# A change to a kernel

A Trainium2 kernel in Tile. Each change is traced through the code before it is run; then its result is given, and at the end why.

## The inputs

From the reference program:

~~~python
D_MODEL = 1024
BATCH = 1
SEQ = 256
DEPTH = 2
HEAD_DIM = 128
HEADS_PER_GROUP = 4
ATT_GROUPS = ((128, 1), (512, 4), (2048, 16))
N_GROUPS = len(ATT_GROUPS)
ATT_WIDTH = N_GROUPS * HEADS_PER_GROUP * HEAD_DIM
ATT_OUT = HEADS_PER_GROUP * HEAD_DIM
ROPE_DIM = HEAD_DIM // 4
ROPE_THETA = 500000.0
NEG_INF = -1e30
HYENA_WIDTH = D_MODEL
HYENA_ORDER = 2
SHORT_CONV = 3
FILTER_EMB = 33
FILTER_HIDDEN = 64
FILTER_INIT_SCALE = 0.05
DECAY_TARGET = 1e-2
FAST_DECAY_PCT = 0.3
SLOW_DECAY_PCT = 1.5
IN_WIDTH = 3 * ATT_WIDTH + 3 * HYENA_WIDTH
N_BRANCH = 2
D_FF = ((8 * D_MODEL // 3 + 255) // 256) * 256
RMS_EPS = 1e-6
kernel_name = "hybrid_dilated_attn_hyena_block"
_drawn_inputs = setup_inputs
def setup_inputs(seed: int = 0) -> dict:
    key = jax.random.key(seed)
    ks = jax.random.split(key, 24)
    def nrm(k, shape, scale):
        return jax.random.normal(k, shape, jnp.float32) * scale
    def gain(k):
        return 1.0 + nrm(k, (DEPTH, D_MODEL), 0.05)
    return {
        "x": nrm(ks[0], (BATCH, SEQ, D_MODEL), 1.0),
        "norm_mix_pre": gain(ks[1]),
        "norm_mix_post": gain(ks[2]),
        "norm_ffn_pre": gain(ks[3]),
        "norm_ffn_post": gain(ks[4]),
        "w_in": nrm(ks[5], (DEPTH, D_MODEL, IN_WIDTH), D_MODEL ** -0.5),
        "conv_w": nrm(ks[6], (DEPTH, SHORT_CONV, 3 * HYENA_WIDTH), SHORT_CONV ** -0.5),
        "conv_b": nrm(ks[7], (DEPTH, 3 * HYENA_WIDTH), 0.02),
        "filt_w1": nrm(ks[8], (DEPTH, FILTER_EMB, FILTER_HIDDEN), FILTER_EMB ** -0.5),
        "filt_b1": nrm(ks[9], (DEPTH, FILTER_HIDDEN), 0.02),
        "filt_freq1": 1.0 + nrm(ks[10], (DEPTH, FILTER_HIDDEN), 0.1),
        "filt_w2": nrm(ks[11], (DEPTH, FILTER_HIDDEN, FILTER_HIDDEN), FILTER_HIDDEN ** -0.5),
        "filt_b2": nrm(ks[12], (DEPTH, FILTER_HIDDEN), 0.02),
        "filt_freq2": 1.0 + nrm(ks[13], (DEPTH, FILTER_HIDDEN), 0.1),
        "filt_w3": nrm(ks[14], (DEPTH, FILTER_HIDDEN, 2 * HYENA_ORDER * HYENA_WIDTH),
                       FILTER_HIDDEN ** -0.5 * FILTER_INIT_SCALE),
        "hyena_bias": nrm(ks[15], (DEPTH, HYENA_ORDER, HYENA_WIDTH), 1.0),
        "w_o_attn": nrm(ks[16], (DEPTH, ATT_OUT, D_MODEL), ATT_OUT ** -0.5),
        "w_o_hyena": nrm(ks[17], (DEPTH, HYENA_WIDTH, D_MODEL), HYENA_WIDTH ** -0.5),
        "w_gate": nrm(ks[18], (DEPTH, D_MODEL, N_BRANCH * D_MODEL), D_MODEL ** -0.5),
        "b_gate": nrm(ks[19], (DEPTH, N_BRANCH * D_MODEL), 0.02),
        "w_out": nrm(ks[20], (DEPTH, D_MODEL, D_MODEL), D_MODEL ** -0.5),
        "w_gate_up": nrm(ks[21], (DEPTH, D_MODEL, 2 * D_FF), D_MODEL ** -0.5),
        "w_down": nrm(ks[22], (DEPTH, D_FF, D_MODEL), D_FF ** -0.5),
    }
def setup_inputs(seed=0):
    import zlib
    import numpy as np
    out = dict(_drawn_inputs(seed))
    spreads = {}
    factors = {'filt_b1': 6.18, 'filt_b2': 6.686, 'filt_freq2': 2.792, 'b_gate': 5.531}
    for name, (base, spread) in spreads.items():
        noise = np.random.default_rng([zlib.crc32(name.encode()), seed]).standard_normal(out[name].shape)
        drawn = base * np.exp(spread * noise) if base else spread * noise
        out[name] = __import__('jax').numpy.asarray(drawn.astype(out[name].dtype))
    for name, factor in factors.items():
        out[name] = (out[name] * factor).astype(out[name].dtype)
    return out
~~~

## The kernel

This version passes the check below.

~~~python
import math
import numpy as np
import concourse.bass as bass
from concourse import mybir
from concourse.masks import make_identity
F32 = mybir.dt.float32
F32R = mybir.dt.float32r
BF16 = mybir.dt.bfloat16
AF = mybir.ActivationFunctionType
OP = mybir.AluOpType
PSUM = bass.MemoryType.PSUM
P = 128
D = 1024
L = 256
DEPTH = 2
KT = D // P
D_FF = 2816
NF = D_FF // P
SCALE = 128 ** -0.5
EPS = 1e-6
MAGIC = 1.5 * 2.0 ** 23
POOL_LO = 5
PC_H, PC_G, PC_OH, PC_OA, PC_OUT, PC_GU, PC_DN = 0, 24, 40, 48, 52, 60, 104
N_PIECES = 126
def trunk(tc, nc, a, out):
    import contextlib
    from collections import deque
    es = contextlib.ExitStack()
    with es:
        es.enter_context(tc.manual_schedule(engines={mybir.EngineType.PE}))
        pool = lambda name, bufs=1, **kw: es.enter_context(tc.tile_pool(name=name, bufs=bufs, **kw))
        cst = pool("cst")
        wp = pool("wp")
        big = pool("big")
        sm = pool("sm")
        ps = pool("ps", space=PSUM)
        def acc():
            return ps.tile([P, 512], F32, tag="ps", bufs=8, name="acc")
        pst = psm = acc
        def bigt(dt=F32, name="big"):
            return big.tile([P, 1024], dt, tag="big", bufs=17, name=name)
        def t512(name):
            return sm.tile([P, 512], F32, tag="t512", bufs=8, name=name)
        def r512(name):
            return sm.tile([P, 512], F32R, tag="r512", bufs=8, name=name)
        def f256(name, dt=F32):
            return sm.tile([P, L], dt, tag="f256", bufs=4, name=name)
        def s1(name):
            return sm.tile([P, 1], F32, tag="s1", bufs=12, name=name)
        def mm(o, lT, r, start, stop):
            nc.tensor.matmul(o, lT, r, start=start, stop=stop)
        def mm3(o, lh, ll, rh, rl, start, stop):
            mm(o, lh, rh, start, False)
            mm(o, lh, rl, False, False)
            mm(o, ll, rh, False, stop)
        def hi_of(o, i):
            nc.scalar.activation(o, i, AF.Copy)
        def lo_of(o, i, h, eng=None):
            (eng or nc.vector).tensor_tensor(o, i, h, op=OP.subtract)
        vtt = nc.vector.tensor_tensor
        ptt = nc.gpsimd.tensor_tensor
        stt = nc.vector.scalar_tensor_tensor
        active, queue = [], deque()
        def tick(most=2):
            while queue and len(active) < most:
                active.append(queue.popleft())
            for g in list(active):
                if next(g, "end") == "end":
                    active.remove(g)
        def drain():
            while active or queue:
                tick()
        TAIL = 6
        START = 6
        def order():
            for l in range(DEPTH):
                for p in range(24):
                    yield a["wq"][l, p], 768, "big" if p in (2, 4) else "wp"
                for p in range(PC_H, PC_OH):
                    yield a["wa"][l, p], 1024, "wp"
                for p in range(24, 48):
                    yield a["wq"][l, p], 768, "wp"
                for p in range(PC_OH, N_PIECES):
                    k = p - PC_OUT
                    w = "big" if 2 <= k < 5 or (l == 1 and 16 <= p - PC_DN < 19) else "wp"
                    yield a["wa"][l, p], 1024, w
        source = order()
        ready = deque()
        count = [0]
        def prefetch():
            nxt = next(source, None)
            if nxt is None:
                return
            src, n, where = nxt
            raw = wp.tile([P, 1024], F32, tag="raw", bufs=3, name="raw")
            nc.sync.dma_start(raw[:, :n], src)
            if where == "big":
                h, lo = bigt(F32R, name="whi"), bigt(F32R, name="wlo")
            else:
                h = wp.tile([P, 1024], F32R, tag="hi", bufs=5, name="whi")
                lo = wp.tile([P, 1024], F32R, tag="lo", bufs=5, name="wlo")
            hi_of(h[:, :n], raw[:, :n])
            count[0] += 1
            lo_of(lo[:, :n], raw[:, :n], h[:, :n], nc.gpsimd if POOL_LO and count[0] % POOL_LO == 0 else None)
            ready.append((h, lo))
        def piece():
            while len(ready) < 3:
                n = len(ready)
                prefetch()
                if len(ready) == n:
                    break
            return ready.popleft()
        X = [cst.tile([P, D], F32, name=f"X{i}") for i in range(2)]
        for i in range(2):
            nc.sync.dma_start(X[i], a["x"][i * P:(i + 1) * P, :])
        ident = cst.tile([P, P], F32, name="ident")
        make_identity(nc, ident)
        mh = cst.tile([P, 1], F32, name="mh")
        nc.vector.memset(mh, -0.5)
        rope = cst.tile([P, 2, 2, 96], F32, name="rope")
        mask = cst.tile([P, 2, 512], F32, name="mask")
        cw = cst.tile([P, DEPTH, 24, 4], F32, name="cw")
        bgt = cst.tile([P, DEPTH, 16], F32, name="bgt")
        fpar = cst.tile([P, DEPTH, 4], F32, name="fpar")
        fw1 = cst.tile([33, DEPTH, 64], F32, name="fw1")
        fw2 = cst.tile([64, DEPTH, P], F32, name="fw2")
        zT = cst.tile([33, L], F32, name="zT")
        dft_h = cst.tile([P, 4, P], F32R, name="dft_h")
        dft_l = cst.tile([P, 4, P], F32R, name="dft_l")
        inv = cst.tile([P, 4, P], F32, name="inv")
        gst = [cst.tile([P, 2, P], F32R, name=f"gst{l}") for l in range(DEPTH)]
        def load_filter_consts():
            nc.sync.dma_start(zT, a["zT"])
            nc.sync.dma_start(fw1, a["fw1"])
            nc.sync.dma_start(fw2, a["fw2"])
            nc.sync.dma_start(fpar, a["fpar"])
            nc.sync.dma_start(bgt, a["bg"])
        def load_consts():
            nc.sync.dma_start(cw, a["cw"])
            nc.sync.dma_start(inv, a["dft"][:, 512:1024].rearrange("p (a b) -> p a b", a=4))
            t = t512("dftraw")
            nc.sync.dma_start(t, a["dft"][:, 0:512])
            hv, lv = (x[:, :, :].rearrange("p a b -> p (a b)") for x in (dft_h, dft_l))
            hi_of(hv, t)
            lo_of(lv, t, hv)
            nc.sync.dma_start(rope, a["rope"])
            nc.sync.dma_start(mask, a["mask"])
        def sine(o, pre, n, par, c0):
            arg = f256("arg")[:n]
            nc.vector.tensor_scalar(arg, pre, par[:n, c0:c0 + 1], par[:n, c0 + 1:c0 + 2], op0=OP.add, op1=OP.mult)
            k = f256("kk")[:n]
            nc.vector.tensor_scalar(k, arg, 1.0 / (2 * math.pi), MAGIC, op0=OP.mult, op1=OP.add)
            nc.vector.tensor_scalar(k, k, MAGIC, None, op0=OP.subtract)
            c1 = 6.28125
            c2 = math.floor((2 * math.pi - c1) * 2 ** 21) / 2 ** 21
            c3 = 2 * math.pi - c1 - c2
            for c in (c1, c2, c3):
                stt(arg, k, -c, arg, op0=OP.mult, op1=OP.add)
            nc.vector.tensor_scalar(arg, arg, math.pi, -math.pi, op0=OP.min, op1=OP.max)
            nc.scalar.activation(o, arg, AF.Sin)
        def filter_mlp(l):
            p1 = psm()
            mm(p1[:64, :L], fw1[:, l, :], zT, True, True)
            h1 = f256("h1")[:64]
            sine(h1, p1[:64, :L], 64, fpar[:, l, :], 0)
            yield
            yield
            yield
            p2 = psm()
            mm(p2[:, :L], fw2[:, l, :], h1, True, True)
            g = f256("g")
            sine(g, p2[:, :L], P, fpar[:, l, :], 2)
            gh = f256("gh", F32R)
            hi_of(gh, g)
            gv = gst[l][:, :, :].rearrange("p a b -> p (a b)")
            hi_of(gv[0:64], g[0:64])
            lo_of(gv[64:128], g[64:128], gh[64:128])
            yield
            yield
        def new_filter(l):
            K = [[[bigt(name=f"K{v}{j}{h}") for h in range(2)] for j in range(2)] for v in range(2)]
            fd = bigt(F32R, name="fd")
            def consts():
                t = t512("dftraw")
                nc.sync.dma_start(t, a["dft"][:, 1024:1536])
                hi_of(fd[:, 0:512], t)
                lo_of(fd[:, 512:1024], t, fd[:, 0:512])
                return
                yield
            return K, [consts()] + [filter_chunk(l, v, cc, K, fd) for cc in range(4) for v in range(2)]
        def filter_chunk(l, v, cc, K, fd):
            w = t512("w3")
            nc.sync.dma_start(w, a["w3"][l, v, cc])
            dec = sm.tile([P, 2, 256], F32, tag="dec", bufs=1, name="dec")
            nc.sync.dma_start(dec, a["dec"][cc])
            bb = sm.tile([P, 256], F32, tag="bb", bufs=1, name="bb")
            nc.sync.dma_start(bb, a["hyb"][l, v, cc * 256:(cc + 1) * 256].partition_broadcast(P))
            sd = t512("sd")
            ptt(sd[:, 0:256], w[:, 0:256], w[:, 256:512], op=OP.add)
            ptt(sd[:, 256:512], w[:, 0:256], w[:, 256:512], op=OP.subtract)
            sh, sl = r512("sh"), r512("sl")
            hi_of(sh, sd)
            lo_of(sl[:64], sd[:64], sh[:64], nc.gpsimd)
            yield
            yield
            Dh, Dl = [], []
            for e in range(2):
                h = psm()
                mm(h, gst[l][:, e, :], sh, True, False)
                mm(h, gst[l][0:64, e, :], sl[0:64], False, True)
                d = t512("dd")
                for q in range(2):
                    vtt(d[:, q * 256:(q + 1) * 256], h[:, q * 256:(q + 1) * 256], dec[:, e, :], op=OP.mult)
                dh, dl = r512("dh"), r512("dl")
                hi_of(dh, d)
                lo_of(dl, d, dh)
                Dh.append(dh)
                Dl.append(dl)
            yield
            yield
            hh, cq = cc // 2, cc % 2
            for s in range(2):
                z = psm()
                for e in range(2):
                    b = (2 * s + e) * P
                    mm3(z[:, e * 256:(e + 1) * 256], fd[:, b:b + P], fd[:, 512 + b:512 + b + P],
                        Dh[e][:, s * 256:(s + 1) * 256], Dl[e][:, s * 256:(s + 1) * 256], True, True)
                ev = f256("ev")
                if s == 0:
                    vtt(ev, z[:, 0:256], bb, op=OP.add)
                else:
                    nc.scalar.activation(ev, z[:, 0:256], AF.Copy)
                k0 = K[v][0][hh][:, cq * 512 + s * 256: cq * 512 + s * 256 + 256]
                k1 = K[v][1][hh][:, cq * 512 + s * 256: cq * 512 + s * 256 + 256]
                vtt(k0, z[:, 256:512], ev, op=OP.add)
                if s == 0:
                    vtt(k1, ev, z[:, 256:512], op=OP.subtract)
                else:
                    vtt(k1, z[:, 256:512], ev, op=OP.subtract)
            yield
        def gain(l, n):
            g = bigt(name="gain")
            nc.sync.dma_start(g, a["gains"][l, n].partition_broadcast(P))
            return g
        def rstd_of(halves):
            ss = sm.tile([P, 2], F32, tag="s2", bufs=4, name="ss")
            for h in range(2):
                jk = sm.tile([P, 512], BF16, tag="junk", bufs=1, name="jk")
                nc.scalar.activation(jk, halves[h], AF.Square, accum_out=ss[:, h:h + 1])
            v = s1("nv")
            ptt(v, ss[:, 0:1], ss[:, 1:2], op=OP.add)
            nc.gpsimd.tensor_scalar(v, v, 1.0 / D, EPS, op0=OP.mult, op1=OP.add)
            r = s1("nr")
            ptt(r, v, mh, op=OP.pow)
            return r
        HALF = [slice(0, 512), slice(512, 1024)]
        def post_norm(i, g, banks):
            with tc.high_priority():
                t = [t512("pn") for h in range(2)]
                for h in range(2):
                    vtt(t[h], banks[h], g[:, HALF[h]], op=OP.mult)
                r = rstd_of(banks)
                for h in range(2):
                    stt(X[i][:, HALF[h]], t[h], r, X[i][:, HALF[h]], op0=OP.mult, op1=OP.add)
        def pre_norm(i, g):
            with tc.high_priority():
                r = rstd_of([X[i][:, s] for s in HALF])
                u = bigt(name="u")
                for s in HALF:
                    stt(u[:, s], X[i][:, s], r, g[:, s], op0=OP.mult, op1=OP.mult)
            return u
        def to_cols(i, u, U):
            UH, UL = U
            with tc.high_priority():
                for h in range(2):
                    t = pst()
                    for q in range(4):
                        nc.tensor.transpose(t[:, q * P:(q + 1) * P], u[:, h * 512 + q * P: h * 512 + (q + 1) * P],
                                            ident)
                    uh = UH[:, i, 4 * h:4 * h + 4, :].rearrange("p a b -> p (a b)")
                    ul = UL[:, i, 4 * h:4 * h + 4, :].rearrange("p a b -> p (a b)")
                    hi_of(uh, t)
                    lo_of(ul, t, uh)
        def new_U():
            return (cst.tile([P, 2, KT, P], F32R, tag="UH", name="UH"),
                    cst.tile([P, 2, KT, P], F32R, tag="UL", name="UL"))
        def col_proj(U):
            UH, UL = U
            wh, wl = piece()
            o = acc()[:, :L]
            for k in range(KT):
                s = slice(k * P, (k + 1) * P)
                mm3(o, wh[:, s], wl[:, s], UH[:, :, k, :], UL[:, :, k, :], k == 0, k == KT - 1)
            return o
        def rows_of(U, o, i, pc, kk, n):
            UH, UL = U
            for k in range(2):
                kt = 2 * kk + k
                w = slice(k * n, (k + 1) * n)
                mm3(o[:, :n], UH[:, i, kt, :], UL[:, i, kt, :], pc[0][:, w], pc[1][:, w], kt == 0, kt == KT - 1)
        def row_proj(l, n, left, mid):
            banks = [[acc() for h in range(2)] for i in range(2)]
            def part(k, i, pc, lr, hs=(0, 1)):
                for h in hs:
                    mm3(banks[i][h], lr[0][:, i * P:(i + 1) * P], lr[1][:, i * P:(i + 1) * P],
                        pc[0][:, HALF[h]], pc[1][:, HALF[h]], k == 0, k == n - 1)
            held = []
            nt = mid[0]
            for k in range(n):
                pc, lr = piece(), left(k)
                part(k, 0, pc, lr)
                if k < n - nt:
                    part(k, 1, pc, lr)
                    tick()
                else:
                    held.append((k, pc, lr))
            g, g2 = gain(l, mid[1]), gain(*mid[2]) if mid[2] else None
            post_norm(0, g, banks[0])
            us = [pre_norm(0, g2)] if g2 else None
            for h in range(2):
                for k, pc, lr in held:
                    part(k, 1, pc, lr, (h,))
            post_norm(1, g, banks[1])
            if g2:
                us.append(pre_norm(1, g2))
            return us
        def ct(T, c, n=1):
            return T[c // 4][:, (c % 4) * L:(c % 4 + n) * L]
        def fold(z):
            f = z.rearrange("p c (r a) -> p c r a", r=4)[:, :, :, 0:32]
            b = z[:, :, ::-1].rearrange("p c (r a) -> p c r a", r=4)[:, :, :, 0:32]
            return f, b
        def conv(v, cc, z, xg, K):
            f, b = fold(z)
            eo = sm.tile([P, 2, 2, P], F32, tag="t512", bufs=8, name="eo")
            ptt(eo[:, 0].rearrange("p c (r a) -> p c r a", r=4), f, b, op=OP.add)
            ptt(eo[:, 1].rearrange("p c (r a) -> p c r a", r=4), f, b, op=OP.subtract)
            yield
            yield
            t = pst()
            for q in range(4):
                nc.tensor.transpose(t[:, q * P:(q + 1) * P], eo[:, q // 2, q % 2, :], ident)
            nh, nl = r512("nh"), r512("nl")
            hi_of(nh, t)
            lo_of(nl, t, nh)
            yield
            Y = []
            for j in range(2):
                zz = psm()
                for s in range(2):
                    mm3(zz[:, s * 256:(s + 1) * 256], dft_h[:, 2 * s + j, :], dft_l[:, 2 * s + j, :],
                        nh[:, s * 256:(s + 1) * 256], nl[:, s * 256:(s + 1) * 256], True, True)
                Kt = K[v][j][cc // 2][:, (cc % 2) * 512:(cc % 2) * 512 + 512]
                t1, t2 = t512("t1"), t512("t2")
                vtt(t1, zz, Kt, op=OP.mult)
                vtt(t2[:, 0:256], zz[:, 0:256], Kt[:, 256:512], op=OP.mult)
                vtt(t2[:, 256:512], zz[:, 256:512], Kt[:, 0:256], op=OP.mult)
                ptt(t1[:, 0:256], t1[:, 0:256], t1[:, 256:512], op=OP.subtract)
                ptt(t1[:, 256:512], t2[:, 0:256], t2[:, 256:512], op=OP.add)
                Y.append(t1)
            yield
            yield
            pq = psm()
            for c in range(2):
                for s in range(2):
                    w = slice(s * 256 + c * P, s * 256 + (c + 1) * P)
                    for j in range(2):
                        mm(pq[:, w], Y[j][:, w], inv[:, 2 * s + j, :], j == 0, j == 1)
            pe = f256("pe")
            nc.scalar.activation(pe, pq[:, 0:256], AF.Copy)
            ys = t512("ys")
            vtt(ys[:, 0:256], pq[:, 256:512], pe, op=OP.add)
            vtt(ys[:, 256:512], pe, pq[:, 256:512], op=OP.subtract)
            f, b = fold(xg)
            for q, w in enumerate((f, b)):
                ptt(w, w, ys[:, q * 256:(q + 1) * 256].rearrange("p (c r a) -> p c r a", c=2, r=4), op=OP.mult)
            yield
            yield
        def shortconv(l, y, u, c):
            w = [cw[:, l, c, q:q + 1] for q in range(4)]
            nc.scalar.activation(y, u, AF.Identity, bias=w[3], scale=w[1])
            stt(y[:, 64:256], u[:, 0:192], w[0], y[:, 64:256], op0=OP.mult, op1=OP.add)
            stt(y[:, 0:192], u[:, 64:256], w[2], y[:, 0:192], op0=OP.mult, op1=OP.add)
            stt(y[:, 1:64], u[:, 192:255], w[0], y[:, 1:64], op0=OP.mult, op1=OP.add)
            stt(y[:, 192:255], u[:, 1:64], w[2], y[:, 192:255], op0=OP.mult, op1=OP.add)
        def rotary(xq, i):
            xq = xq.rearrange("p (h d) -> p h d", d=P)
            x1, x2 = xq[:, :, 0:16], xq[:, :, 16:32]
            cs, sn = (rope[:, i, q, 0:48].rearrange("p (h d) -> p h d", d=16) for q in range(2))
            rt = sm.tile([P, 4, 48], F32, tag="rt", bufs=2, name="rt")
            v4 = [rt[:, q, :].rearrange("p (h d) -> p h d", d=16) for q in range(4)]
            ptt(v4[0], x1, cs, op=OP.mult)
            ptt(v4[1], x2, sn, op=OP.mult)
            ptt(v4[2], x2, cs, op=OP.mult)
            ptt(v4[3], x1, sn, op=OP.mult)
            ptt(x1, v4[0], v4[1], op=OP.subtract)
            ptt(x2, v4[2], v4[3], op=OP.add)
        def attend(s, qk, vt, OT):
            GG = [bigt(name="G") for _ in range(2)]
            G = [GG[0][:, 0:512], GG[0][:, 512:1024], GG[1][:, 0:512]]
            for g in range(3):
                t = pst()
                for q in range(4):
                    j, i = q // 2, q % 2
                    nc.tensor.transpose(t[:, q * P:(q + 1) * P], qk[i][:, j * 384 + g * P: j * 384 + (g + 1) * P],
                                        ident)
                if g < 2:
                    nc.scalar.activation(G[g], t, AF.Copy)
                else:
                    nc.vector.tensor_copy(G[g], t)
                if g:
                    yield
            S = bigt(name="S")
            for i in range(2):
                sp = psm()
                mm(sp[:, 0:256], G[0][:, i * P:(i + 1) * P], G[0][:, 256:512], True, True)
                for g in (1, 2):
                    mm(sp[:, P + g * P:2 * P + g * P], G[g][:, i * P:(i + 1) * P],
                       G[g][:, 256 + i * P:256 + (i + 1) * P], True, True)
                Si = S[:, HALF[i]]
                mx, nm, den, rd = s1("mx"), s1("nm"), s1("den"), s1("rd")
                nc.vector.tensor_tensor_reduce(out=Si, in0=sp, in1=mask[:, i, :], scale=1.0, scalar=-3.0e38,
                                               op0=OP.add, op1=OP.max, accum_out=mx)
                nc.gpsimd.tensor_scalar(nm, mx, -SCALE, None, op0=OP.mult)
                nc.scalar.activation(Si, Si, AF.Exp, bias=nm, scale=SCALE, accum_out=den)
                nc.vector.reciprocal(rd, den)
                nc.vector.tensor_scalar(Si, Si, rd, None, op0=OP.mult)
            yield
            yield
            yield
            PT = bigt(name="PT")
            for i in range(2):
                t = pst()
                for q in range(4):
                    nc.tensor.transpose(t[:, q * P:(q + 1) * P], S[:, i * 512 + q * P:i * 512 + (q + 1) * P], ident)
                if i:
                    nc.scalar.activation(PT[:, HALF[i]], t, AF.Copy)
                else:
                    nc.vector.tensor_copy(PT[:, HALF[i]], t)
            yield
            op = psm()
            for i in range(2):
                for b in range(4):
                    kt = b if b < 2 else i
                    g = 0 if b < 2 else b - 1
                    w = slice(kt * 384 + g * P, kt * 384 + (g + 1) * P)
                    mm(op[:, i * P:(i + 1) * P], vt[:, w], PT[:, i * 512 + b * P:i * 512 + (b + 1) * P], b == 0, b == 3)
            w = slice(s * L, (s + 1) * L)
            hi_of(OT[0][:, w], op[:, :L])
            lo_of(OT[1][:, w], op[:, :L], OT[0][:, w])
            yield
        def qkv_out(j, i, o, qk, vt):
            if j < 2:
                w = slice(j * 384, (j + 1) * 384)
                nc.scalar.activation(qk[i][:, w], o[:, :384], AF.Copy)
                rotary(qk[i][:, w], i)
            else:
                nc.scalar.activation(vt[:, i * 384:(i + 1) * 384], o[:, :384], AF.Copy)
        def mixer(l, us, K):
            U = new_U()
            qk = [bigt(name="qk") for i in range(2)]
            o = [[acc() for i in range(2)] for j in range(2)]
            pcs = []
            to_cols(0, us[0], U)
            for n in range(START):
                pcs.append(piece())
                rows_of(U, o[n // 4][0], 0, pcs[n], n % 4, 384)
            to_cols(1, us[1], U)
            for n in range(START):
                rows_of(U, o[n // 4][1], 1, pcs[n], n % 4, 384)
            for n in range(START, 8):
                pc = piece()
                for i in range(2):
                    rows_of(U, o[n // 4][i], i, pc, n % 4, 384)
            for j in range(2):
                for i in range(2):
                    qkv_out(j, i, o[j][i], qk, None)
            OT = bigt(F32R, name="OTH"), bigt(F32R, name="OTL")
            def slot(s, qk):
                vt = bigt(name="vt")
                for j in range(3) if s else (2,):
                    o = [acc() for i in range(2)]
                    for kk in range(4):
                        pc = piece()
                        for i in range(2):
                            rows_of(U, o[i], i, pc, kk, 384)
                        if kk < 3:
                            tick()
                    for i in range(2):
                        qkv_out(j, i, o[i], qk, vt)
                    tick()
                return attend(s, qk, vt, OT)
            queue.append(slot(0, qk))
            queue.append(slot(1, [bigt(name="qk") for i in range(2)]))
            X1 = [bigt(name="X1") for h in range(2)]
            X2 = [bigt(name="X2") for h in range(2)]
            for cc in range(4):
                hv = t512("hv")
                for T, c0 in ((None, 0), (X1, 8), (X2, 16)):
                    for q in range(2):
                        c = 2 * cc + q
                        shortconv(l, ct(T, c) if T else hv[:, q * L:(q + 1) * L], col_proj(U), c0 + c)
                        tick()
                x1c, x2c = (ct(T, 2 * cc, 2).rearrange("p (c n) -> p c n", c=2) for T in (X1, X2))
                hvc = hv[:, :].rearrange("p (c n) -> p c n", c=2)
                def both(cc=cc, hvc=hvc, x1c=x1c, x2c=x2c):
                    yield from conv(0, cc, hvc, x1c, K)
                    yield from conv(1, cc, x1c, x2c, K)
                queue.append(both())
            GT = [bigt(name="GT") for h in range(4)]
            for c in range(16):
                nc.scalar.activation(ct(GT, c), col_proj(U), AF.Sigmoid, bias=bgt[:, l, c:c + 1])
                tick()
            for s in (2, 3):
                att = slot(s, [bigt(name="qk") for i in range(2)])
                if s == 2:
                    drain()
                queue.append(att)
            ZH, ZL = [], []
            for h in range(2):
                zh, zl = bigt(F32R, name="zh"), bigt(F32R, name="zl")
                hi_of(zh, X2[h])
                lo_of(zl, X2[h], zh)
                ZH.append(zh)
                ZL.append(zl)
            for c in range(8):
                wh, wl = piece()
                o = acc()
                for k in range(KT):
                    s = slice(k * P, (k + 1) * P)
                    mm3(o[:, :L], wh[:, s], wl[:, s], ct(ZH, k), ct(ZL, k), k == 0, k == KT - 1)
                vtt(ct(GT, 8 + c), ct(GT, 8 + c), o[:, :L], op=OP.mult)
                tick()
            drain()
            MH = [bigt(F32R, name="MH") for h in range(2)]
            ML = [bigt(F32R, name="ML") for h in range(2)]
            for c in range(8):
                if c % 2 == 0:
                    wh, wl = piece()
                o = acc()
                for k in range(4):
                    s = slice((c % 2) * 512 + k * P, (c % 2) * 512 + (k + 1) * P)
                    mm3(o[:, :L], wh[:, s], wl[:, s], ct([OT[0]], k), ct([OT[1]], k), k == 0, k == 3)
                g0 = ct(GT, c)
                vtt(g0, g0, o[:, :L], op=OP.mult)
                vtt(g0, g0, ct(GT, 8 + c), op=OP.add)
                hi_of(ct(MH, c), g0)
                lo_of(ct(ML, c), g0, ct(MH, c))
            return row_proj(l, KT, lambda k: (ct(MH, k), ct(ML, k)), (TAIL, 1, (l, 2)))
        def ffn(l, us):
            U = new_U()
            HF = [bigt(name="HF") for f in range(6)]
            o = [acc() for i in range(2)]
            pcs = []
            hn = t512("hn")
            for i in range(2):
                to_cols(i, us[i], U)
                for n in range(4):
                    if i == 0:
                        pcs.append(piece())
                    rows_of(U, o[i], i, pcs[n], n, 512)
                sl = f256("silu")
                nc.scalar.activation(sl, o[i][:, 0:256], AF.Silu)
                vtt(hn[:, i * 256:(i + 1) * 256], o[i][:, 256:512], sl, op=OP.mult)
            def first():
                yield
                t = pst()
                for q in range(4):
                    f, i = q // 2, q % 2
                    nc.tensor.transpose(t[:, q * P:(q + 1) * P], hn[:, i * 256 + f * P:i * 256 + (f + 1) * P], ident)
                nc.scalar.activation(HF[0][:, 0:512], t, AF.Copy)
                yield
            queue.appendleft(first())
            for f in range(2, NF):
                oa, ob = col_proj(U), col_proj(U)
                sl = f256("silu")
                nc.scalar.activation(sl, oa, AF.Silu)
                vtt(ct(HF, f), ob, sl, op=OP.mult)
                tick()
            def left(f):
                hs = r512("hs")
                hi_of(hs[:, :L], ct(HF, f))
                lo_of(hs[:, L:], ct(HF, f), hs[:, :L])
                return hs[:, :L], hs[:, L:]
            return row_proj(l, NF, left, (3, 3, (l + 1, 0)) if l + 1 < DEPTH else (TAIL, 3, None))
        g = gain(0, 0)
        for _ in range(3):
            prefetch()
        load_filter_consts()
        us = [pre_norm(i, g) for i in range(2)]
        queue.extend(filter_mlp(l) for l in range(DEPTH))
        K, jobs = new_filter(0)
        queue.extend(jobs)
        load_consts()
        for l in range(DEPTH):
            us = mixer(l, us, K)
            if l + 1 < DEPTH:
                K, jobs = new_filter(l + 1)
                queue.extend(jobs)
            us = ffn(l, us)
        for i in range(2):
            nc.sync.dma_start(out[i * P:(i + 1) * P, :], X[i])
PERM = 4 * (np.arange(L) % 64) + np.arange(L) // 64
def _tables():
    c = {}
    inv = (np.float32(500000.0) ** (-np.arange(0, 32, 2, dtype=np.float32) / np.float32(32))).astype(np.float32)
    ang = PERM.astype(np.float32)[:, None] * inv[None, :]
    rope = np.stack([np.cos(ang), np.sin(ang)], 1).astype(np.float32)
    rope = np.tile(rope, (1, 1, 6)).reshape(2, P, 2, 96).transpose(1, 0, 2, 3)
    c["rope"] = np.ascontiguousarray(rope)
    mask = np.full((P, 2, 512), -1e30, np.float32)
    for i in range(2):
        tq = PERM[i * P:(i + 1) * P][:, None]
        ok0 = np.abs(tq - PERM[None, :]) <= 64
        tk = PERM[i * P:(i + 1) * P][None, :]
        ok1 = (tq % 4 == tk % 4) & (np.abs(tq - tk) <= 256)
        ok2 = (tq % 16 == tk % 16) & (np.abs(tq - tk) <= 1024)
        mask[:, i, :][np.concatenate([ok0, ok1, ok2], 1)] = 0.0
    c["mask"] = mask
    m = np.arange(P)
    n = 4 * (m % 32) + m // 32
    freq = 2 * np.pi * (np.arange(256) + 0.5) / 512
    fr = [freq[:P], freq[255 - m]]
    blocks = []
    for fn in (np.cos, np.sin):
        for j in range(2):
            blocks.append(fn((n[:, None] - 127.5) * fr[j][None, :]))
    for fn in (np.cos, np.sin):
        for j in range(2):
            blocks.append(fn(fr[j][:, None] * (n[None, :] - 127.5)) / 256)
    for fn in (np.cos, np.sin):
        for e in range(2):
            blocks.append(fn((2 * m[:, None] + e) * freq[None, :P]))
    c["dft"] = np.concatenate(blocks, 1).astype(np.float32)
    t = np.linspace(0.0, 1.0, L, dtype=np.float32)[:, None]
    w = (2.0 * np.pi * np.arange(L, dtype=np.float32)[:, None] / L).astype(np.float32)
    f = np.linspace(1e-4, 15, 16, dtype=np.float32)[None, :]
    z = np.concatenate([t, np.cos(f * w), -np.sin(f * w)], -1).astype(np.float32)
    eo = np.concatenate([np.arange(0, L, 2), np.arange(1, L, 2)])
    c["zT"] = np.ascontiguousarray(z[eo].T)
    deltas = np.linspace(math.log(1e-2) / 1.5, math.log(1e-2) / 0.3, D, dtype=np.float32)
    dec = np.exp(-t * np.abs(deltas)[None, :]).astype(np.float32)[eo]
    c["dec"] = np.ascontiguousarray(dec.reshape(2, P, 4, 256).transpose(2, 1, 0, 3))
    return c
def _col_pieces(w):
    k, n = w.shape
    return w.reshape(k // P, P, n // P, P).transpose(2, 1, 0, 3).reshape(n // P, P, k)
def _pack(i):
    d = _tables()
    d["x"] = np.ascontiguousarray(i["x"][0][PERM])
    d["gains"] = np.stack([i["norm_mix_pre"], i["norm_mix_post"], i["norm_ffn_pre"], i["norm_ffn_post"]], 1)
    wa = np.empty((DEPTH, N_PIECES, P, 1024), np.float32)
    wq = np.empty((DEPTH, 48, P, 768), np.float32)
    for l in range(DEPTH):
        win = i["w_in"][l]
        hv, x1, x2 = (_col_pieces(win[:, 4608 + q * D:4608 + (q + 1) * D]) for q in range(3))
        for cc in range(4):
            c = slice(2 * cc, 2 * cc + 2)
            wa[l, PC_H + 6 * cc:PC_H + 6 * cc + 6] = np.concatenate([hv[c], x1[c], x2[c]])
        wa[l, PC_G:PC_G + 16] = _col_pieces(i["w_gate"][l])
        wa[l, PC_OH:PC_OH + 8] = _col_pieces(i["w_o_hyena"][l])
        wa[l, PC_OA:PC_OA + 4] = _col_pieces(i["w_o_attn"][l]).reshape(4, 2, P, 512).transpose(0, 2, 1, 3).reshape(
            4, P, 1024)
        wa[l, PC_OUT:PC_OUT + 8] = i["w_out"][l].reshape(8, P, D)
        gu = i["w_gate_up"][l].reshape(D, 2, D_FF)
        wa[l, PC_GU:PC_GU + 4] = gu[:, :, :256].reshape(4, 2, P, 512).transpose(0, 2, 1, 3).reshape(4, P, 1024)
        for q in range(2):
            wa[l, PC_GU + 4 + q:PC_GU + 44:2] = _col_pieces(gu[:, q, 256:])
        wa[l, PC_DN:PC_DN + NF] = i["w_down"][l].reshape(NF, P, D)
        q = win[:, :4608].reshape(4, 2, P, 3, 3, 4, P)
        wq[l] = q.transpose(5, 3, 0, 2, 1, 4, 6).reshape(48, P, 768)
    d["wa"], d["wq"] = wa, wq
    cwb = np.concatenate([i["conv_w"], i["conv_b"][:, None, :]], 1)
    d["cw"] = np.ascontiguousarray(cwb.reshape(DEPTH, 4, 24, P).transpose(3, 0, 2, 1))
    d["bg"] = np.ascontiguousarray(i["b_gate"].reshape(DEPTH, 16, P).transpose(2, 0, 1))
    fp = np.stack([i["filt_b1"], i["filt_freq1"], i["filt_b2"], i["filt_freq2"]], -1)
    d["fpar"] = np.ascontiguousarray(np.concatenate([fp, fp], 1).transpose(1, 0, 2))
    d["fw1"] = np.ascontiguousarray(i["filt_w1"].transpose(1, 0, 2))
    w2 = i["filt_w2"]
    d["fw2"] = np.ascontiguousarray(np.concatenate([w2, w2], 2).transpose(1, 0, 2))
    w3 = i["filt_w3"].reshape(DEPTH, 64, 2, 2, 4, 256).transpose(0, 2, 4, 1, 3, 5)
    w3 = w3.reshape(DEPTH, 2, 4, 64, 512)
    d["w3"] = np.ascontiguousarray(np.concatenate([w3, w3], 3))
    d["hyb"] = i["hyena_bias"]
    return d
_OUT_SHAPE = (L, D)
def kernel(**inputs):
    import concourse.bacc as _bacc
    import concourse.tile as _tile
    from concourse.bass_utils import run_bass_kernel_spmd as _run
    arrays = {k: np.ascontiguousarray(v) for k, v in _pack({k: np.asarray(v) for k, v in inputs.items()}).items()}
    nc = _bacc.Bacc("TRN2", target_bir_lowering=False, num_devices=1)
    feeds, aps = {}, {}
    for name, v in arrays.items():
        feeds[f"in_{name}_dram"] = v
        aps[name] = nc.dram_tensor(f"in_{name}_dram", v.shape, mybir.dt.from_np(v.dtype), kind="ExternalInput").ap()
    out = nc.dram_tensor("out_0_dram", _OUT_SHAPE, F32, kind="ExternalOutput").ap()
    with _tile.TileContext(nc, schedule_with_timeline_sim=True) as tc:
        trunk(tc, nc, aps, out)
    r = _run(nc, [feeds], core_ids=[0])
    y = r.results[0]["out_0_dram"]
    res = np.empty((1, L, D), np.float32)
    res[0, PERM] = y
    return res
~~~

## The check

Each version is built for the chip and then run in the instruction-level simulator with its race detector on. The run must end, and the outputs must be finite and agree with the reference within bounds. A version can fail by a data race, a semaphore race, a deadlock, NaN or inf, wrong values, a read of memory that it has not written, or a refusal by the build. The simulator fills memory that was never written with NaN and refuses most reads of bytes that still belong to an earlier tile. Tile gives a tile its slot at its first write; tiles of one tag take their slots in the order in which the code first writes them, while other ready work may be reordered; a deadlock over slots is found when the kernel is built. The race detector takes semaphore waits and drains, with what follows from them, as order. Queue order serves between TensorE's matmuls and transposes, except in the row-tile case below; on another engine it does not order a compute instruction's write after an earlier compute instruction's read, whatever the distance. It also counts as data races, when nothing orders them, two engines on one PSUM bank and 32-partition quadrant, reads included; two matmuls from different row tiles of one tiling mode into one bank and quadrant; and two Pool instructions in which different Q7 cores both read or both write the same 16 partitions, the cores being counted from each operand's start partition. A wait on an engine's compute instruction covers its earlier compute instructions. Most reads of SBUF or PSUM bytes last written under another tensor's name are refused, padding included.

## Change 1, to the kernel above

~~~diff
--- before.py
+++ after.py
@@ -40,7 +40,7 @@
         def bigt(dt=F32, name="big"):
             return big.tile([P, 1024], dt, tag="big", bufs=17, name=name)
         def t512(name):
-            return sm.tile([P, 512], F32, tag="t512", bufs=8, name=name)
+            return sm.tile([P, 512], F32, tag="t512", bufs=7, name=name)
         def r512(name):
             return sm.tile([P, 512], F32R, tag="r512", bufs=8, name=name)
         def f256(name, dt=F32):
@@ -117,14 +117,15 @@
         make_identity(nc, ident)
         mh = cst.tile([P, 1], F32, name="mh")
         nc.vector.memset(mh, -0.5)
-        rope = cst.tile([P, 2, 2, 96], F32, name="rope")
-        mask = cst.tile([P, 2, 512], F32, name="mask")
+        rope = cst.tile([P, 2, 2, 48], F32, name="rope")
+        mask = cst.tile([P, 2, 512], BF16, name="mask")
         cw = cst.tile([P, DEPTH, 24, 4], F32, name="cw")
         bgt = cst.tile([P, DEPTH, 16], F32, name="bgt")
         fpar = cst.tile([P, DEPTH, 4], F32, name="fpar")
-        fw1 = cst.tile([33, DEPTH, 64], F32, name="fw1")
-        fw2 = cst.tile([64, DEPTH, P], F32, name="fw2")
-        zT = cst.tile([33, L], F32, name="zT")
+        fc = bigt(name="fc")
+        zT = fc[0:33, 0:256]
+        fw1 = fc[0:33, 256:384].rearrange("p (l a) -> p l a", l=DEPTH)
+        fw2 = fc[0:64, 384:640].rearrange("p (l a) -> p l a", l=DEPTH)
         dft_h = cst.tile([P, 4, P], F32R, name="dft_h")
         dft_l = cst.tile([P, 4, P], F32R, name="dft_l")
         inv = cst.tile([P, 4, P], F32, name="inv")
@@ -144,7 +145,9 @@
             hi_of(hv, t)
             lo_of(lv, t, hv)
             nc.sync.dma_start(rope, a["rope"])
-            nc.sync.dma_start(mask, a["mask"])
+            t = bigt(name="mask32")
+            nc.sync.dma_start(t, a["mask"].rearrange("p a b -> p (a b)"))
+            nc.gpsimd.tensor_copy(mask[:, :, :].rearrange("p a b -> p (a b)"), t)
         def sine(o, pre, n, par, c0):
             arg = f256("arg")[:n]
             nc.vector.tensor_scalar(arg, pre, par[:n, c0:c0 + 1], par[:n, c0 + 1:c0 + 2], op0=OP.add, op1=OP.mult)
@@ -246,20 +249,18 @@
             ss = sm.tile([P, 2], F32, tag="s2", bufs=4, name="ss")
             for h in range(2):
                 jk = sm.tile([P, 512], BF16, tag="junk", bufs=1, name="jk")
-                nc.scalar.activation(jk, halves[h], AF.Square, accum_out=ss[:, h:h + 1])
-            v = s1("nv")
-            ptt(v, ss[:, 0:1], ss[:, 1:2], op=OP.add)
-            nc.gpsimd.tensor_scalar(v, v, 1.0 / D, EPS, op0=OP.mult, op1=OP.add)
-            r = s1("nr")
+                nc.scalar.activation(jk, halves[h], AF.Square, scale=D ** -0.5, accum_out=ss[:, h:h + 1])
+            v, r = s1("nv"), s1("nr")
+            nc.gpsimd.tensor_scalar(v, ss[:, 0:1], ss[:, 1:2], EPS, op0=OP.add, op1=OP.add)
             ptt(r, v, mh, op=OP.pow)
             return r
         HALF = [slice(0, 512), slice(512, 1024)]
         def post_norm(i, g, banks):
             with tc.high_priority():
                 t = [t512("pn") for h in range(2)]
+                r = rstd_of(banks)
                 for h in range(2):
                     vtt(t[h], banks[h], g[:, HALF[h]], op=OP.mult)
-                r = rstd_of(banks)
                 for h in range(2):
                     stt(X[i][:, HALF[h]], t[h], r, X[i][:, HALF[h]], op0=OP.mult, op1=OP.add)
         def pre_norm(i, g):
@@ -298,7 +299,7 @@
                 kt = 2 * kk + k
                 w = slice(k * n, (k + 1) * n)
                 mm3(o[:, :n], UH[:, i, kt, :], UL[:, i, kt, :], pc[0][:, w], pc[1][:, w], kt == 0, kt == KT - 1)
-        def row_proj(l, n, left, mid):
+        def row_proj(l, n, left, mid, late=()):
             banks = [[acc() for h in range(2)] for i in range(2)]
             def part(k, i, pc, lr, hs=(0, 1)):
                 for h in hs:
@@ -317,9 +318,12 @@
             g, g2 = gain(l, mid[1]), gain(*mid[2]) if mid[2] else None
             post_norm(0, g, banks[0])
             us = [pre_norm(0, g2)] if g2 else None
+            queue.extend(late)
             for h in range(2):
                 for k, pc, lr in held:
                     part(k, 1, pc, lr, (h,))
+                    if late:
+                        tick()
             post_norm(1, g, banks[1])
             if g2:
                 us.append(pre_norm(1, g2))
@@ -332,7 +336,7 @@
             return f, b
         def conv(v, cc, z, xg, K):
             f, b = fold(z)
-            eo = sm.tile([P, 2, 2, P], F32, tag="t512", bufs=8, name="eo")
+            eo = sm.tile([P, 2, 2, P], F32, tag="t512", bufs=7, name="eo")
             ptt(eo[:, 0].rearrange("p c (r a) -> p c r a", r=4), f, b, op=OP.add)
             ptt(eo[:, 1].rearrange("p c (r a) -> p c r a", r=4), f, b, op=OP.subtract)
             yield
@@ -386,7 +390,7 @@
         def rotary(xq, i):
             xq = xq.rearrange("p (h d) -> p h d", d=P)
             x1, x2 = xq[:, :, 0:16], xq[:, :, 16:32]
-            cs, sn = (rope[:, i, q, 0:48].rearrange("p (h d) -> p h d", d=16) for q in range(2))
+            cs, sn = (rope[:, i, q, :].rearrange("p (h d) -> p h d", d=16) for q in range(2))
             rt = sm.tile([P, 4, 48], F32, tag="rt", bufs=2, name="rt")
             v4 = [rt[:, q, :].rearrange("p (h d) -> p h d", d=16) for q in range(4)]
             ptt(v4[0], x1, cs, op=OP.mult)
@@ -464,21 +468,28 @@
             to_cols(0, us[0], U)
             for n in range(START):
                 pcs.append(piece())
+                if n == START - 2:
+                    to_cols(1, us[1], U)
                 rows_of(U, o[n // 4][0], 0, pcs[n], n % 4, 384)
-            to_cols(1, us[1], U)
+                tick()
             for n in range(START):
                 rows_of(U, o[n // 4][1], 1, pcs[n], n % 4, 384)
+                tick()
             for n in range(START, 8):
                 pc = piece()
                 for i in range(2):
                     rows_of(U, o[n // 4][i], i, pc, n % 4, 384)
+                tick()
             for j in range(2):
                 for i in range(2):
                     qkv_out(j, i, o[j][i], qk, None)
             OT = bigt(F32R, name="OTH"), bigt(F32R, name="OTL")
-            def slot(s, qk):
+            def slot(s, qk, then=None):
                 vt = bigt(name="vt")
                 for j in range(3) if s else (2,):
+                    if j == 2 and then:
+                        drain()
+                        then()
                     o = [acc() for i in range(2)]
                     for kk in range(4):
                         pc = piece()
@@ -511,18 +522,19 @@
             for c in range(16):
                 nc.scalar.activation(ct(GT, c), col_proj(U), AF.Sigmoid, bias=bgt[:, l, c:c + 1])
                 tick()
+            ZH, ZL = [], []
+            def z_split():
+                for h in range(2):
+                    zh, zl = bigt(F32R, name="zh"), bigt(F32R, name="zl")
+                    hi_of(zh, X2[h])
+                    lo_of(zl, X2[h], zh)
+                    ZH.append(zh)
+                    ZL.append(zl)
             for s in (2, 3):
-                att = slot(s, [bigt(name="qk") for i in range(2)])
+                att = slot(s, [bigt(name="qk") for i in range(2)], z_split if s == 3 else None)
                 if s == 2:
                     drain()
                 queue.append(att)
-            ZH, ZL = [], []
-            for h in range(2):
-                zh, zl = bigt(F32R, name="zh"), bigt(F32R, name="zl")
-                hi_of(zh, X2[h])
-                lo_of(zl, X2[h], zh)
-                ZH.append(zh)
-                ZL.append(zl)
             for c in range(8):
                 wh, wl = piece()
                 o = acc()
@@ -547,7 +559,7 @@
                 hi_of(ct(MH, c), g0)
                 lo_of(ct(ML, c), g0, ct(MH, c))
             return row_proj(l, KT, lambda k: (ct(MH, k), ct(ML, k)), (TAIL, 1, (l, 2)))
-        def ffn(l, us):
+        def ffn(l, us, late):
             U = new_U()
             HF = [bigt(name="HF") for f in range(6)]
             o = [acc() for i in range(2)]
@@ -578,16 +590,17 @@
                 vtt(ct(HF, f), ob, sl, op=OP.mult)
                 tick()
             def left(f):
-                hs = r512("hs")
+                hs = r512("hs") if l + 1 == DEPTH and f % 2 else sm.tile([P, 512], F32R, tag="hs", bufs=5, name="hs")
                 hi_of(hs[:, :L], ct(HF, f))
                 lo_of(hs[:, L:], ct(HF, f), hs[:, :L])
                 return hs[:, :L], hs[:, L:]
-            return row_proj(l, NF, left, (3, 3, (l + 1, 0)) if l + 1 < DEPTH else (TAIL, 3, None))
+            return row_proj(l, NF, left, (3, 3, (l + 1, 0)) if l + 1 < DEPTH else (TAIL, 3, None),
+                            late)
         g = gain(0, 0)
+        us = [pre_norm(i, g) for i in range(2)]
         for _ in range(3):
             prefetch()
         load_filter_consts()
-        us = [pre_norm(i, g) for i in range(2)]
         queue.extend(filter_mlp(l) for l in range(DEPTH))
         K, jobs = new_filter(0)
         queue.extend(jobs)
@@ -596,8 +609,10 @@
             us = mixer(l, us, K)
             if l + 1 < DEPTH:
                 K, jobs = new_filter(l + 1)
-                queue.extend(jobs)
-            us = ffn(l, us)
+                queue.extend(jobs[:-2])
+                jobs = jobs[-2:]
+            us = ffn(l, us, jobs)
+            jobs = []
         for i in range(2):
             nc.sync.dma_start(out[i * P:(i + 1) * P, :], X[i])
 PERM = 4 * (np.arange(L) % 64) + np.arange(L) // 64
@@ -606,7 +621,7 @@
     inv = (np.float32(500000.0) ** (-np.arange(0, 32, 2, dtype=np.float32) / np.float32(32))).astype(np.float32)
     ang = PERM.astype(np.float32)[:, None] * inv[None, :]
     rope = np.stack([np.cos(ang), np.sin(ang)], 1).astype(np.float32)
-    rope = np.tile(rope, (1, 1, 6)).reshape(2, P, 2, 96).transpose(1, 0, 2, 3)
+    rope = np.tile(rope, (1, 1, 3)).reshape(2, P, 2, 48).transpose(1, 0, 2, 3)
     c["rope"] = np.ascontiguousarray(rope)
     mask = np.full((P, 2, 512), -1e30, np.float32)
     for i in range(2):
~~~

### Trace

1. The hunks in order.
- `t512` and `eo`: tag `t512` goes from 8 slots to 7.
- `rope` is narrowed to 48 columns and `mask` becomes BF16. `zT`, `fw1` and `fw2` become views of one `big` tile `fc`.
- `load_consts`: the mask is staged through `mask32`, a `big` tile, and cast on Pool.
- `rstd_of`: Square gets `scale=D ** -0.5`; one Pool `tensor_scalar` has a pointer scalar and an immediate.
- `post_norm`: `rstd_of` comes first.
- `row_proj`: a `late` list, with ticks in the held loop.
- `rotary`: full rope slice.
- `mixer`: `to_cols(1)` moves to n=4 and ticks are added; `slot` gets `then`; `z_split` moves into slot 3.
- `ffn.left`: new tag `hs`, 5 slots.
- Main: `pre_norm` before the prefetches; the last two filter jobs become `late`.
- `_tables`: rope tiled by 3.

2. Space, since a 10 KiB tag appears.
- cst: X 8192, ident 512, mh 32, rope 768, mask 2048, cw 768, bgt 128, fpar 32, dft_h, dft_l and inv 6144, gst 2048, UH and UL 16384. Sum 37056.
- wp: raw 12288, hi 20480, lo 20480. Sum 53248.
- big: 17*4096 = 69632.
- sm: t512 14336, r512 16384, f256 4096, s1 384, dec 2048, bb 1024, s2 128, junk 1024, rt 1536, hs 10240. Sum 51200.
- Total 211136. The Trainium skill's SBUF page gives about 208 KiB usable on trn2, which is 212992. It fits, with about 1,700 bytes left.

3. `fc`: who writes what is read? `zT = fc[0:33, 0:256]` is read whole and DMA'd whole from (33, 256). `fw1` is columns 256:384 as (33, 2, 64), matching `filt_w1.transpose(1,0,2)`. `fw2` is columns 384:640 as (64, 2, 128). The matmuls read only `fw1[:, l, :]`, `zT` and `fw2[:, l, :]`, all within written bytes of the same tile. Columns from 640 on are never read. Both matmul operands start at partition 0.

4. `mask32` and BF16. `a["mask"].rearrange("p a b -> p (a b)")` is [128, 1024], filling `t` completely, and the Pool copy reads SBUF and writes SBUF. -1e30 in bf16 is still huge and 0 is exact. `tensor_tensor_reduce` has one PSUM input (`sp`) and one SBUF input, which the PSUM page permits. Masked scores still exponentiate to 0.

5. Rope: the table becomes (256,2,48), then (2,128,2,48), then (128,2,2,48), equal to the tile. `rope[:, i, q, :]` splits into 3 by 16 as before.

6. `rstd_of`: 1024^-0.5 is 1/32 exactly, so each accumulator holds its share of the mean. The scalar op computes ss0 + ss1 + EPS, the old v. `ss[:, 1:2]` is a [P,1] fp32 pointer, written by the second ACTIVATE before use. All Pool operands start at partition 0, so each core keeps its own partitions. In `post_norm` ACT and DVE both read `banks[h]`; Tile orders two engines on one bank.

7. `big` at the start of layer 0. First writes: g, u0, u1, piece 2's pair, fc, mask32, piece 4's pair: 9. The new ticks number 6+6+2 = 14. Ticks 1 to 6 run both `filter_mlp`; tick 7 writes `fd` (10) and starts chunk 0, chunk 1 follows at tick 8. A chunk writes K on its fifth call, ticks 11 and 12, giving four K tiles (14). The qk pair makes 16 with nothing released. Chunk cc=2 then needs four more, after g, u0, u1, fc and mask32 have lost their last readers. No cycle.

8. Does `to_cols(1)` at n=4 starve weights? By n=4 the `hi` tag holds pieces 0, 1, 3, 5, 6: five. At n=5 piece 7 needs a sixth and waits for `rows_of` on piece 0 with i=1, a PE instruction that does not need piece 7. The PSUM count is four `o` banks plus transposes plus chunk banks that are released within a step; eight suffice.

9. `t512` with 7. Suppose at worst that four `hv` are alive while two `both` generators run, leaving 3. One conv's product step needs t1, t2, t1 and then reuses t2: 3. If A holds two t1 and B's step begins, B's t1 takes the last slot and its t2 waits for A's `pq` matmuls. Those stand before B's `pq` in PE order and, of the `t512` tiles, read only A's t1, so they free two. Then t2 and t1 of B fit, its second t2 reuses the first's slot, and `ys` follows. A late `hv` waits for the same `pq`; only a few accumulators pile up meanwhile. No circular wait.

10. `late` in layer 0. jobs[-2:] are (cc=3, v=0) and (cc=3, v=1). The earlier seven jobs have 20 ticks in `ffn` and 19 in `row_proj`, enough for three pairs of six calls. Six held ticks (2 halves by 3 pieces) give each late chunk five yields and its end. All eight K tiles were first written by cc=2, so late chunks take no `big` slot. Before them: HF 6, K 8, fd 1, gains 2, exactly 17; would `u0` be an eighteenth? No: `left(k)` for all 22 k has run in the loop, so HF can be released by copies that do not depend on `u0`. For layer 1 `late` is empty.

11. `hs`. In layer 0 three are held out of 5. In layer 1, f = 16..21 are held: three in `hs`, three in `r512` (8). The `bufs` value agrees at each use. Two chunks in `r512`: B's last two wait for `sh`, `sl` of B, freed by matmuls that precede. That closes too.

12. `z_split` inside slot 3 at j == 2. Every `both` was drained after slot 2, so X2 is final; `drain()` there finishes attention 2. Live `big`: X2 2, GT 4, OT 2, qk 2, z 4, then vt 1: 15; attention 3 adds G 2 for 17, and S waits for qk or X2, which have earlier last readers. `ZH`, `ZL` are filled before the c loop reads them. `o` is allocated after the drain.

13. Weighing. No fault survives. The riskiest new access is the `big` tag at the layer-0 tail, where 17 are full when the gains arrive, closed by `pc, lr = piece(), left(k)`, which ends every HF read before `u0`. Space closes narrowly. The forecast is a pass, with an unforeseen slot deadlock the main remaining risk.

Verdict before the run: it passes the check (chance of passing: 80 in 100).

### Result

The version passed the check.

## Why change 1 passed

A near version deadlocked:

~~~text
DeadlockException: Deadlock detected!
Tile whi_242 (needed by I-244, InstActivation from kernel.py::57) is waiting for a slot of tag 'hi' of pool 'wp' (bufs=5); all of that tag's slots are held by whi_100, whi_106, whi_194, whi_218, whi_230.
Tile raw_375 (needed by I-376, InstDMACopy from kernel.py::96) is waiting for a slot of tag 'raw' (without tag= or offset=, a tile's tag is its name) of pool 'wp' (bufs=3); all of that tag's slots are held by raw_240, raw_302, raw_320.
If the tiles on a line above must be live at the same time, raise bufs= for their tag or give some of them another tag.
  line 698, in kernel: with _tile.TileContext(nc, schedule_with_timeline_sim=True) as tc:
~~~

From that version to this one (the hunks that bear on the fault; 14 others are left out):

~~~diff
--- before.py
+++ after.py
@@ -28,5 +28,5 @@
     es = contextlib.ExitStack()
     with es:
-        es.enter_context(tc.manual_schedule(engines={mybir.EngineType.PE, mybir.EngineType.DVE, mybir.EngineType.Activation, mybir.EngineType.Pool, mybir.EngineType.SP}))
+        es.enter_context(tc.manual_schedule(engines={mybir.EngineType.PE}))
         pool = lambda name, bufs=1, **kw: es.enter_context(tc.tile_pool(name=name, bufs=bufs, **kw))
         cst = pool("cst")
@@ -465,19 +469,26 @@
             for n in range(START):
                 pcs.append(piece())
+                if n == START - 2:
+                    to_cols(1, us[1], U)
                 rows_of(U, o[n // 4][0], 0, pcs[n], n % 4, 384)
-            to_cols(1, us[1], U)
+                tick()
             for n in range(START):
                 rows_of(U, o[n // 4][1], 1, pcs[n], n % 4, 384)
+                tick()
             for n in range(START, 8):
                 pc = piece()
                 for i in range(2):
                     rows_of(U, o[n // 4][i], i, pc, n % 4, 384)
+                tick()
             for j in range(2):
                 for i in range(2):
                     qkv_out(j, i, o[j][i], qk, None)
             OT = bigt(F32R, name="OTH"), bigt(F32R, name="OTL")
-            def slot(s, qk):
+            def slot(s, qk, then=None):
                 vt = bigt(name="vt")
                 for j in range(3) if s else (2,):
+                    if j == 2 and then:
+                        drain()
+                        then()
                     o = [acc() for i in range(2)]
                     for kk in range(4):
~~~

The place most at risk is the `hi` tag at the start of `mixer`. Pieces 2 and 4 go to `big`, so after `piece()` at n=4 the five slots hold pieces 0, 1, 3, 5 and 6. At n=5 piece 7 needs a sixth, which frees only after the second-row matmuls, `rows_of(U, o[n // 4][1], 1, pcs[n], n % 4, 384)`. Those read the columns that `to_cols(1, us[1], U)` writes through `hi_of(uh, t)` on ScalarE.

The near version lists Activation in `manual_schedule` and calls `to_cols(1, us[1], U)` after the loop. ScalarE then has to run piece 7's `hi_of` first, while the copy that would free a slot stands behind it. The message fits: `whi_242`, a tile needed by an InstActivation, waits on five held `hi` slots. Likely it is piece 7; the message does not name pieces. The `raw` line follows from it, since `raw_240` waits to be split.

Here two lines differ. `engines={mybir.EngineType.PE}` leaves ScalarE free to reorder, and `if n == START - 2:` puts the copy ahead of piece 7. The first kernel kept the late call with PE alone and passed, so that line sufficed there; the move alone under five manual engines is not run. The rule, a fixed order plus a slot held by later work, comes from the code and the message.

On a chip. No chip run of this version is shown, and a pass in the simulator leaves that open.

The trace in hindsight. Step 8 reached the deciding place: "At n=5 piece 7 needs a sixth and waits for `rows_of` on piece 0 with i=1" is right, and so is its list 0, 1, 3, 5, 6. It closed on PE order alone and left out the ScalarE copy in `to_cols(1)` that those matmuls read, the link on which the near version broke. The total of 211136 bytes, the 14 ticks, the 17 `big` tiles and the six held ticks recount correctly. Step 13 ranked the layer-0 tail of `big` as riskiest, while the near run broke on `hi`. The pass settles the slot doubts of steps 7, 9, 10 and 12 for the build; step 9's peak of four `hv` was estimated, not traced.

To carry over. Where prefetched tiles share a tag, follow a full slot's release back through every operand of the releasing instruction, and check on each engine held to code order that no producer of those operands stands behind the write that waits for the slot.
